# A change to a kernel

A Trainium2 kernel in raw Bass. Each change is traced through the code before it is run; then its result is given, and at the end why.

## The inputs

From the reference program:

~~~python
D_MODEL = 2048
BATCH = 1
SEQ = 512
DEPTH = 1
CHUNK = 64
HEAD_DIM = 64
EPS = 1e-5
A_Q_HEADS = 16
A_KV_HEADS = 4
A_GROUP = A_Q_HEADS // A_KV_HEADS
A_WINDOW = 128
A_PREV_CHUNKS = A_WINDOW // CHUNK - 1
A_WIDTH = A_Q_HEADS * HEAD_DIM
A_KV_WIDTH = A_KV_HEADS * HEAD_DIM
B_HEADS = 16
B_PREV_CHUNKS = 8
B_REL_CLIP = 256
B_WIDTH = B_HEADS * HEAD_DIM
IN_WIDTH = A_WIDTH + 2 * A_KV_WIDTH + 3 * B_WIDTH
D_FF = 4 * D_MODEL
NEG_INF = -1e30
kernel_name = "gated_chunk_hybrid_swa_relbias_encoder"
_drawn_inputs = setup_inputs
def setup_inputs(seed: int = 0) -> dict:
    key = jax.random.key(seed)
    ks = jax.random.split(key, 16)
    f32 = jnp.float32
    def w(k, shape, fan_in):
        return jax.random.normal(k, shape, f32) * (fan_in ** -0.5)
    return {
        "x": jax.random.normal(ks[0], (BATCH, SEQ, D_MODEL), f32),
        "norm_mix_g": 1.0 + 0.05 * jax.random.normal(ks[1], (DEPTH, D_MODEL), f32),
        "w_in": w(ks[2], (DEPTH, D_MODEL, IN_WIDTH), D_MODEL),
        "a_sinks": 0.5 * jax.random.normal(ks[3], (DEPTH, A_KV_HEADS, A_GROUP), f32),
        "b_rel_bias": 0.1 * jax.random.normal(ks[4], (DEPTH, B_HEADS, 2 * B_REL_CLIP + 1), f32),
        "w_branch_a": w(ks[5], (DEPTH, A_WIDTH, D_MODEL), A_WIDTH),
        "w_branch_b": w(ks[6], (DEPTH, B_WIDTH, D_MODEL), B_WIDTH),
        "w_gate": w(ks[7], (DEPTH, D_MODEL, 2 * D_MODEL), D_MODEL),
        "w_out": w(ks[8], (DEPTH, D_MODEL, D_MODEL), D_MODEL),
        "norm_mlp_g": 1.0 + 0.05 * jax.random.normal(ks[9], (DEPTH, D_MODEL), f32),
        "w_mlp_in": w(ks[10], (DEPTH, D_MODEL, D_FF), D_MODEL),
        "w_mlp_out": w(ks[11], (DEPTH, D_FF, D_MODEL), D_FF),
        "norm_final_g": 1.0 + 0.05 * jax.random.normal(ks[12], (D_MODEL,), f32),
    }
def setup_inputs(seed=0):
    import zlib
    import numpy as np
    out = dict(_drawn_inputs(seed))
    spreads = {}
    factors = {'norm_mix_g': 4.055, 'a_sinks': 52.776, 'b_rel_bias': 8.0, 'norm_mlp_g': 2.921}
    for name, (base, spread) in spreads.items():
        noise = np.random.default_rng([zlib.crc32(name.encode()), seed]).standard_normal(out[name].shape)
        drawn = base * np.exp(spread * noise) if base else spread * noise
        out[name] = __import__('jax').numpy.asarray(drawn.astype(out[name].dtype))
    for name, factor in factors.items():
        out[name] = (out[name] * factor).astype(out[name].dtype)
    return out
~~~

## The kernel

This version passes the check below. Parts that the changes do not touch are left out, as marked.

~~~python
from contextlib import ExitStack
import numpy as np
import concourse.bass as bass
from concourse import mybir
F32 = mybir.dt.float32
F32R = mybir.dt.float32r
ALU = mybir.AluOpType
ACT = mybir.ActivationFunctionType
AX = mybir.AxisListType
P = 128
D = 2048
SEQ = 512
CHUNK = 64
DH = 64
A_HEADS, A_KV, B_HEADS = 16, 4, 16
HEADS = A_HEADS + B_HEADS
A_WIDTH, A_KVW, B_WIDTH = A_HEADS * DH, A_KV * DH, B_HEADS * DH
REL = 256
D_FF = 4 * D
EPS = 1e-5
MASKED = -1e30
LOWEST = -3.0e38
KB = D // P
TT = SEQ // P
CB = 256
KU = 4
QC = 512
LAND, SPLIT = 4, 2
KP = KB // 2
FORMS = 7
SUBS = D_FF // CB
UP_UNITS = 4 * SUBS
IN_TURN = ((0, 0), (0, 1), (1, 0), (1, 1), (0, 2), (0, 3), (1, 2), (1, 3))
UP_ORDER = (list(IN_TURN) + [(s, v) for s in range(2, SUBS - 2) for v in range(4)]
            + [(SUBS - 2 + s, v) for s, v in IN_TURN])
UP_FORM = (0, 3, 5, 1, 4, 2, 6)
CHUNKS = SUBS // 4
STEPS = 2 * CHUNKS
PIECES = 2 * FORMS
RING, RAW_SLOTS, FORM_SLOTS = 4, 12, 10
QUARTERS = (0, 2, 1, 3)
BLOCK_OF, SUM_OF = {0: 0, 3: 3, 5: 2}, {1: 0, 4: 1, 2: 2, 6: 3}
FORM_ORDER = (6, 1, 4, 0, 2, 3, 5)
FORMS_AT = {7: (6,), 8: (1,), 10: (4,), 11: (0,), 12: (2,), 13: (3, 5)}
ADDED = (None, (1, 1, 0), (0, 1, 1), (0, 0, 0), (1, 1, 1), (0, 1, 0), (1, 0, 0))
STRIP = 512
REL_ROW = 640
BLOCKS = ([("k", "a", 0), ("v", "a", 0), ("q", "a", 0), ("q", "a", 1), ("k", "b", 0), ("q", "a", 2),
# ... lines 49 to 55 left out
SCORES_AT = [13 + 2 * k for k in range(16)] + [46, 48, 51, 53, 56, 59, 62, 65, 68, 71, 74, 76, 78, 81, 83, 85]
TURN_AT = [n + 1 for n in SCORES_AT]
PV_AT = [n + 2 for n in SCORES_AT]
PV_AT[28] = 81
def block_no(kind, mixer, index):
    return BLOCKS.index((kind, mixer, index))
def ready_count(c):
    return sum(kind != "g" for kind, _, _ in BLOCKS[:c + 1])
def slot_of(mixer, g):
    return 1 if mixer == "a" else g % 2
def up_place(s, v):
    return UP_ORDER.index((s, v))
def form_places():
    now, spare, places = list(range(FORMS)), list(range(FORMS, FORM_SLOTS)), []
    for _ in range(CHUNKS):
        places.append(now)
        now, spare = [spare[0], now[0], now[1], spare[1], now[2], now[3], spare[2]], now[4:]
    return places
def form_count(c, f):
    return FORMS * c + (FORM_ORDER.index(f) if c else f) + 1
def head_tiles(h):
    out, at = [], 0
    for t in range(TT):
        first = max(0, t - 1) if h < A_HEADS else 0
        n = (t - first + 1) * P
        if h < A_HEADS:
            bank, col = ((4, 0), (4, P), (5, 0), (5, 2 * P))[t]
        else:
            bank, col = ((4, 0), (4, P), (5, 0), (6, 0))[t]
        out.append((first, n, bank, col, at))
        at += n
    return out
def bank_end(h, t):
    tiles = head_tiles(h)
    return max(i for i in range(TT) if tiles[i][2] == tiles[t][2]) + 1
PV_BANK = 7
PROBS = sum(n for _, n, _, _, _ in head_tiles(HEADS - 1))
def build(nc, x, w_in, a_sinks, b_rel_bias, w_branch_a, w_branch_b, w_gate, w_out,
          norm_final_g, x_features, norm_gains, identity_in, alibi_in, up_units, down_blocks, out):
    rel_rows = nc.dram_tensor("rel_rows", (B_HEADS, REL_ROW), F32, kind="Internal").ap()
    hidden_rows = nc.dram_tensor("hidden_rows", (CHUNKS, 4, P, 4, CB), F32, kind="Internal").ap()
    down_totals = nc.dram_tensor("down_totals", (CHUNKS, 2, 4, P, 4, QC), F32, kind="Internal").ap()
# ... lines 98 to 100 left out
    def rows(w):
        return w[0].rearrange("(k p) n -> p k n", p=P)
    win, wga, wba, wbb = rows(w_in), rows(w_gate), rows(w_branch_a), rows(w_branch_b)
    wout = rows(w_out)
    with ExitStack() as ctx:
        def sb(name, shape, dt=F32, into=ctx):
            return into.enter_context(nc.sbuf_tensor(name, shape, dt))
        def sem(name):
            return ctx.enter_context(nc.semaphore(name))
        bank = ctx.enter_context(nc.psum_tensor("bank", [P, 8, 512], F32))
# ... lines 111 to 198 left out
        up_raw = [up_raw01[:, 0], up_raw01[:, 1], up_raw2[:]]
# ... lines 200 to 216 left out
        rel_table = side[0:B_HEADS, D:D + REL_ROW]
        def v_part(s, part):
            return v_parts[:, s, :, :, part * DH:(part + 1) * DH].rearrange("p t h d -> p (t h) d")
        def block_parts(c):
# ... lines 221 to 258 left out
        unit_used = sem("unit_used")
# ... lines 260 to 291 left out
        up_landed = [sem(f"up_landed{k}") for k in range(3)]
        up_summed = sem("up_summed")
# ... lines 294 to 306 left out
        totals_copied = sem("totals_copied")
        totals_added = sem("totals_added")
# ... lines 309 to 323 left out
        NBR = D // CB
        SQUARED_X = 4 * 2
        SQUARED_H = 4 * TT
        WARM_UP = 16
        SPREAD_BANK = 6
        def quad_of(i):
            return 4 * ((i + 1) % 2)
        def up_bank(s):
            return 4 * ((s + 1) % 2)
        def up_products(s, j0, j1, step=1):
            group = bank[:, up_bank(s):up_bank(s) + 4, :].rearrange("p b (h n) -> p (b h) n", n=CB)
            return group[:, j0:j1:step, :]
        def down_bank(m, j):
            return (((6, 0)[m % 2]), 2, 4, (6, 0)[m % 2], 4, 2, 4)[j]
        def raw_of(i):
            return down_raw[i % RAW_SLOTS].rearrange("p k n -> p (k n)")
        block = ctx.enter_context(nc.Block())
        @block.sync
        def _(sp):
            def load(b, u, src, width):
                s = u % LAND
                if not (isinstance(b, int) and b == 0):
                    sp.wait_ge(unit_lo, 4 * b + (u - LAND + 1))
                dst = landing[:, s, :].rearrange("p (k n) -> p k n", n=width)
                sp.dma_start(dst, src).then_inc(unit_landed[s], 16)
            def load_block(b, w, col, units=4):
                for u in range(units):
                    load(b, u, w[:, KU * u:KU * (u + 1), bass.ds(col, CB)], CB)
            def strip(h):
                if h >= 2:
                    sp.wait_ge(biased, TT * (h - 1))
                if h < A_HEADS:
                    sp.dma_start(strips[:, h % 2, 0:2 * P], alibi_in[h]).then_inc(strip_landed[h % 2], 16)
                else:
                    if h == A_HEADS:
                        sp.wait_ge(rel_stored, 16)
                    row = bass.AP(rel_rows.tensor, (h - A_HEADS) * REL_ROW, [[1, P], [1, STRIP]])
                    sp.dma_start(strips[:, h % 2, :], row).then_inc(strip_landed[h % 2], 16)
            def load_x(k0, k1, landed):
                sp.dma_start(feat[:, k0:k1, :], x_blocks[:, k0:k1, :]).then_inc(landed, 16)
# ... lines 364 to 394 left out
            def load_branches(b, nb):
                for u in range(2):
                    load(b, u, wba[:, KU * u:KU * (u + 1), bass.ds(nb * CB, CB)], CB)
                for u in range(2):
                    load(b, 2 + u, wbb[:, KU * u:KU * (u + 1), bass.ds(nb * CB, CB)], CB)
# ... lines 400 to 416 left out
            def store_hidden(s):
                sp.wait_ge(hidden_ready, s + 1)
                sp.dma_start(hidden_rows[s // 4, :, :, s % 4, :].rearrange("b p n -> p b n"), hidden_out[:])\
                    .then_inc(hidden_stored, 16)
            for n, (s, v) in enumerate(UP_ORDER):
                if n < 2:
                    sp.wait_ge(unit_lo, 4 * B4 - 2 + 2 * n)
                elif n == 2:
                    sp.wait_ge(unit_used, 4 * B4)
                else:
                    sp.wait_ge(up_lo_done, n - 2)
                sp.dma_start(up_raw[n % 3][:, 0:4, :].rearrange("p b n -> p (b n)"), up_units[s, v])\
                    .then_inc(up_landed[n % 3], 16)
                if n >= 6 and UP_ORDER[n - 6][1] == 3 and UP_ORDER[n - 6][0] < SUBS - 2:
                    store_hidden(UP_ORDER[n - 6][0])
            def load_raw(i):
                m, j, h = i // PIECES, i % PIECES // 2, i % 2
                src = down_blocks[m // 2, m % 2, BLOCK_OF[j]] if j in BLOCK_OF else down_totals[m // 2, m % 2, SUM_OF[j]]
                sp.dma_start(down_raw[i % RAW_SLOTS], src[:, 2 * h:2 * h + 2, :]).then_inc(down_landed[i % RAW_SLOTS], 16)
            def load_hidden(c, b, dst):
                sp.dma_start(dst, hidden_rows[c, b]).then_inc(blocks_landed[b], 16)
            sp.wait_ge(up_used, UP_UNITS - 4)
            sp.wait_ge(hidden_stored, 16 * 4)
            load_hidden(0, 2, token_block[:])
            load_hidden(0, 3, raw_form[places[0][6]])
            load_hidden(0, 0, raw_form[places[0][0]])
            load_hidden(0, 1, raw_form[places[0][3]])
            sp.wait_ge(up_lo_done, UP_UNITS - 1)
            sp.wait_ge(totals_added, 16 * 4 * STEPS)
            load_raw(0)
            load_raw(1)
            sp.wait_ge(up_lo_done, UP_UNITS)
            load_raw(2)
            load_raw(3)
            sp.wait_ge(up_used, UP_UNITS)
            for i in range(4, 8):
                load_raw(i)
# ... lines 454 to 480 left out
        def _(act):
            def split(b, u):
                act.wait_ge(unit_landed[u % LAND], 16 * b + 16)
                if not (isinstance(b, int) and 4 * b + u < SPLIT):
                    act.wait_ge(unit_used, 4 * b + (u - SPLIT + 1))
                nc.scalar.activation(w_hi[:, u % SPLIT, :], landing[:, u % LAND, :], ACT.Copy).then_inc(unit_hi, 1)
            def norm_block(i):
                if i == 0:
                    act.wait_ge(x_start_landed, 16)
                elif i == 2 or i % 4 == 0:
                    act.wait_ge(x_landed[i // 4], 16)
                nc.scalar.activation(xn_hi[:, i, :], feat[:, i, :], ACT.Copy,
                                     scale=gains[:, 0, i:i + 1]).then_inc(norm_hi, 1)
            def roots(t0, t1, count):
                act.wait_ge(var_ready, count)
                nc.scalar.activation(stat[:, 2, t0:t1], stat[:, 1, t0:t1], ACT.Sqrt).then_inc(root_ready, 1)
            def rms_to_all():
                act.wait_ge(row_made, 1)
                nc.scalar.activation(rms_row[:], bank[:, SPREAD_BANK, :], ACT.Copy).then_inc(row_ready, 1)
            def evacuate(c):
# ... lines 501 to 515 left out
                src, hi, _ = block_parts(c)
                nc.scalar.activation(hi, src, ACT.Copy).then_inc(proj_hi, 1)
            def exponentials(h):
                act.wait_ge(max_ready, h + 1)
                if h < A_HEADS:
                    nc.scalar.activation(sink_exp[:], neg_max[:], ACT.Exp, bias=sinks[:, h:h + 1])
                for t, (_, n, _, _, at) in enumerate(head_tiles(h)):
                    nc.scalar.activation(probs[:, at:at + n], probs[:, at:at + n], ACT.Exp,
                                         bias=neg_max[:, t:t + 1], accum_out=row_sum[:, t:t + 1])\
                        .then_inc(exp_done, 1)
            def turned_probs(h):
                for t, (first, n, bk, col, _) in enumerate(head_tiles(h)):
                    act.wait_ge(pt_done, TT * h + bank_end(h, t))
                    nc.scalar.activation(pt_hi[:, t, first * P:first * P + n], bank[:, bk, col:col + n], ACT.Copy)\
                        .then_inc(pt_hi_done, 1)
            def attended(h):
                act.wait_ge(pv_done, h + 1)
                o = (h % 2) * DH
                if h >= 2:
                    act.wait_ge(att_ready, h - 1)
                nc.scalar.activation(from_v_lo[o:o + DH, :], bank[DH:P, PV_BANK, :], ACT.Copy)\
                    .then_inc(att_lo, 1)
            def stage(n):
                if n in PV_AT:
                    attended(PV_AT.index(n))
                if n in SCORES_AT:
                    exponentials(SCORES_AT.index(n))
                if n in TURN_AT:
                    turned_probs(TURN_AT.index(n))
                if n % KU == 0:
                    evacuate(n // KU - 1)
# ... lines 547 to 576 left out
            def outputs_hi(groups):
                for g in groups:
                    if g == KB // 2 - 1:
                        act.wait_ge(att_ready, HEADS)
                    nc.scalar.activation(at_hi[:, 2 * g:2 * g + 2, :], feat[:, 2 * g:2 * g + 2, :], ACT.Copy)\
                        .then_inc(at_hi_done, 1)
# ... lines 583 to 587 left out
            def gates(s, m, nb):
                act.wait_ge(scaled_ready, 2 * nb + (m + 1 + N_BLOCKS1 - 4))
                nc.scalar.activation(gate[:, s, m], gate[:, s, m], ACT.Sigmoid).then_inc(gate_ready, 1)
# ... lines 591 to 610 left out
            def merged_part(nb):
                act.wait_ge(merged, nb + 1)
                nc.scalar.activation(xn_hi[:, 2 * nb:2 * nb + 2, :], feat[:, 2 * nb:2 * nb + 2, :], ACT.Copy)\
                    .then_inc(merged_hi, 1)
# ... lines 615 to 622 left out
            def form_high(kp):
                act.wait_ge(form_summed, 4 if kp < 4 else 8 if kp < 6 else 11)
                nc.scalar.activation(form_hi[kp], form_raw[kp][:, 0:FORMS, :], ACT.Copy).then_inc(form_hi_done, 1)
# ... lines 626 to 632 left out
            def up_high(n):
                act.wait_ge(up_summed, 3 * n + 3)
                if n == 0:
                    act.wait_ge(unit_used, 4 * (B3 + 6) + 4)
                elif n == 1:
                    act.wait_ge(unit_used, 4 * B4)
                else:
                    act.wait_ge(up_used, n - 1)
                nc.scalar.activation(up_hi[n % 2], up_raw[n % 3][:, 1:8, :], ACT.Copy).then_inc(up_hi_done, 1)
            def first_product(s):
                act.wait_ge(up_used, up_place(s, 3) + 1)
                if s >= 2:
                    act.wait_ge(mixed, 5 * (s - 2) + 1)
                nc.scalar.activation(first_term[:, s % 2, :], up_products(s, 0, 1)[:, 0, :], ACT.Copy)\
                    .then_inc(first_copied, 1)
            def sum_squares(k):
                act.wait_ge(tile_added, 4 * TT)
                if k:
                    act.wait_ge(squared, SQUARED_X + k)
                t, q = k % TT, k // TT
                nc.scalar.activation(unused_squares[:], x_tok[:, t, q * QC:(q + 1) * QC], ACT.Square,
                                     accum_out=squares[:, t, q:q + 1]).then_inc(squared, 1)
# ... lines 655 to 663 left out
            def form_split_hi(c, f):
                if f in (0, 3, 6):
                    act.wait_ge(blocks_landed[(0, 1, 3)[f // 3]], 16 * (c + 1))
                else:
                    act.wait_ge(block_summed, 4 * c + {1: 1, 2: 2, 4: 3, 5: 4}[f])
                k = places[c][f]
                nc.scalar.activation(split_form[k][:, 1], raw_form[k], ACT.Copy).then_inc(split_form_hi, 1)
            def piece_high(i):
                act.wait_ge(down_landed[i % RAW_SLOTS], 16 * (i // RAW_SLOTS) + 16)
                if i == 0:
                    act.wait_ge(up_used, UP_UNITS - 1)
                elif i < RING:
                    act.wait_ge(up_used, UP_UNITS)
                else:
                    act.wait_ge(piece_used, i - RING + 1)
                nc.scalar.activation(ring[i % RING][:, 0, :], raw_of(i), ACT.Copy).then_inc(piece_hi, 1)
            def final_squares(q, t, k):
                if k >= 4:
                    act.wait_ge(squared, SQUARED_X + SQUARED_H + k - 3)
                nc.scalar.activation(unused_down[:, k % 4, :], x_tok[:, t, q * QC:(q + 1) * QC], ACT.Square,
                                     accum_out=squares[:, t, q:q + 1]).then_inc(squared, 1)
            for i in range(PIECES * STEPS):
# ... lines 686 to 688 left out
                if i == 1:
                    act.wait_ge(up_used, UP_UNITS)
                    first_product(SUBS - 1)
                piece_high(i)
# ... lines 693 to 695 left out
                if m == STEPS - 1 and p >= 3 and p < 7:
                    if p == 3:
                        act.wait_ge(evacuated, PIECES * (STEPS - 1))
                    for k in (2 * p - 6, 2 * p - 5):
                        final_squares((0, 2)[k // 4], k % 4, k)
# ... lines 701 to 713 left out
            def final_scale(t0, group, left):
                roots(t0, t0 + 2, 2 + group)
                act.wait_ge(inverse_ready, 2 + group)
                act.wait_ge(gained, 3 + group)
                for t in (t0, t0 + 1):
                    part = x_tok[:, t, 0:D // 2] if left else x_tok[:, t, D // 2:D]
                    nc.scalar.activation(part, part, ACT.Copy, scale=stat[:, 5, t:t + 1]).then_inc(act_scaled, 1)
            final_scale(0, 0, True)
            act.wait_ge(evacuated, ends + 13)
# ... lines 723 to 727 left out
        def _(dve):
            steps = [0]
            def step(ins):
                steps[0] += 1
                ins.then_inc(stat_step, 1)
                dve.wait_ge(stat_step, steps[0])
            def split(b, u):
                dve.wait_ge(unit_hi, 4 * b + (u + 1))
                s = u % SPLIT
                nc.vector.tensor_tensor(w_lo[:, s, :], landing[:, u % LAND, :], w_hi[:, s, :].bitcast(F32),
                                        ALU.subtract).then_inc(unit_lo, 1)
            def inverse_rms(t0, t1, squares_count, roots_count):
                dve.wait_ge(squared, squares_count)
                total, v, root, r, a, c = (stat[:, k, t0:t1] for k in range(6))
                step(nc.vector.tensor_reduce(total, squares[:, t0:t1, :], AX.X, ALU.add))
                nc.vector.tensor_scalar(v, total, 1.0 / D, EPS, ALU.mult, ALU.add).then_inc(var_ready, 1)
                dve.wait_ge(root_ready, roots_count)
                step(nc.vector.reciprocal(r, root))
# ... lines 746 to 751 left out
            def to_rows(t_inverse):
                shape = [P, TT, P]
                nc.vector.tensor_tensor(rms_diagonal, identity[:].unsqueeze(1).broadcast_to(shape),
                                        t_inverse.unsqueeze(2).broadcast_to(shape), ALU.mult)\
                    .then_inc(diagonal_ready, 1)
            def norm_block(i):
                dve.wait_ge(norm_hi, i + 1)
                nc.vector.scalar_tensor_tensor(out=xn_lo[:, i, :], in0=feat[:, i, :],
                                               scalar=gains[:, 0, i:i + 1], in1=xn_hi[:, i, :].bitcast(F32),
                                               op0=ALU.mult, op1=ALU.subtract).then_inc(norm_lo, 1)
            def by_token(blocks):
                return rms_row[:].unsqueeze(1).broadcast_to([P, blocks, SEQ])
            def scale_block(c):
                kind, mixer, i = BLOCKS[c]
                dve.wait_ge(unit_used, KU * (c + 1))
                if c == 0:
                    dve.wait_ge(row_ready, 1)
# ... lines 769 to 792 left out
            def block_lo(c):
                if BLOCKS[c][0] == "g":
                    return
                dve.wait_ge(proj_hi, ready_count(c))
                src, hi, lo = block_parts(c)
                nc.vector.tensor_tensor(lo, src, hi.bitcast(F32), ALU.subtract).then_inc(proj_ready, 1)
            def biased_scores(h):
                s = h % 2
# ... lines 801 to 807 left out
                for t, (_, n, bk, col, at) in enumerate(head_tiles(h)):
                    part = strips[:, s, 0:n]
                    reverse = bass.AP(part.tensor, part.offset + n - 1, [part.ap[0], [-1, n]])
                    nc.vector.tensor_tensor_reduce(
                        out=probs[:, at:at + n], in0=bank[:, bk, col:col + n], in1=reverse, scale=1.0,
                        scalar=LOWEST, op0=ALU.add, op1=ALU.max, accum_out=row_max[:, t:t + 1]).then_inc(biased, 1)
                dve.wait_ge(biased, TT * (h + 1))
                if h < A_HEADS:
# ... lines 816 to 819 left out
            def attended(h):
                dve.wait_ge(att_lo, h + 1)
                o = (h % 2) * DH
                nc.vector.tensor_tensor(feat[o:o + DH, h // 2, :], bank[0:DH, PV_BANK, :],
                                        from_v_lo[o:o + DH, :], ALU.add).then_inc(att_ready, 1)
            sum_steps = [0]
            def normalise(h):
                dve.wait_ge(exp_done, TT * (h + 1))
                if h < A_HEADS:
                    sum_steps[0] += 1
                    nc.vector.tensor_tensor(row_max[:], row_sum[:], sink_exp[:], ALU.add).then_inc(sum_step, 1)
                    dve.wait_ge(sum_step, sum_steps[0])
                sum_steps[0] += 1
                nc.vector.reciprocal(row_inv[:], row_max[:] if h < A_HEADS else row_sum[:]).then_inc(sum_step, 1)
                dve.wait_ge(sum_step, sum_steps[0])
                for t, (_, n, _, _, at) in enumerate(head_tiles(h)):
                    nc.vector.tensor_scalar(probs[:, at:at + n], probs[:, at:at + n], row_inv[:, t:t + 1], None,
                                            ALU.mult).then_inc(probs_ready, 1)
            def turned_probs(h):
                for t, (first, n, bk, col, _) in enumerate(head_tiles(h)):
                    dve.wait_ge(pt_hi_done, TT * h + bank_end(h, t))
                    nc.vector.tensor_tensor(pt_lo[:, t, first * P:first * P + n], bank[:, bk, col:col + n],
                                            pt_hi[:, t, first * P:first * P + n].bitcast(F32), ALU.subtract)\
                        .then_inc(pt_lo_done, 1)
# ... lines 844 to 860 left out
            for t in range(TT):
# ... lines 862 to 864 left out
                for g in (2, 3):
# ... lines 866 to 868 left out
                    nc.vector.tensor_tensor_reduce(
                        out=probs[:, (g - 2) * QC:(g - 1) * QC], in0=part, in1=part, scale=1.0, scalar=0.0,
                        op0=ALU.mult, op1=ALU.add, accum_out=squares[:, t, g:g + 1]).then_inc(others_squared, 1)
            dve.wait_ge(others_squared, 2 * TT)
            dve.wait_ge(sinks_landed, 16)
# ... lines 874 to 907 left out
            def scaled_a(b, s, nb):
                dve.wait_ge(unit_used, 4 * b + 2)
                dve.wait_ge(gate_ready, 2 * nb + 2)
                nc.vector.tensor_tensor(feat[:, bass.ds(2 * nb, 2), :], gate[:, s, 0], bank[:, 0:2, :], ALU.mult)\
                    .then_inc(branch_a, 1)
            def merge_b(b, s, nb):
                dve.wait_ge(unit_used, 4 * b + 4)
                nc.vector.tensor_tensor(gate[:, s, 1], gate[:, s, 1], bank[:, 2:4, :], ALU.mult)\
                    .then_inc(branch_b, 1)
                dve.wait_ge(branch_a, nb + 1)
                dve.wait_ge(branch_b, nb + 1)
                nc.vector.tensor_tensor(feat[:, bass.ds(2 * nb, 2), :], feat[:, bass.ds(2 * nb, 2), :],
                                        gate[:, s, 1], ALU.add).then_inc(merged, 1)
            def gate_logits(b, s, m, nb):
                dve.wait_ge(unit_used, 4 * b + 4)
                dve.wait_ge(merged, nb - 1)
                nc.vector.tensor_tensor(gate[:, s, m], bank[:, 2 * m:2 * m + 2, :], by_token(2), ALU.mult)\
                    .then_inc(scaled_ready, 1)
# ... lines 926 to 949 left out
            def merged_part(nb):
                dve.wait_ge(merged_hi, nb + 1)
                nc.vector.tensor_tensor(xn_lo[:, 2 * nb:2 * nb + 2, :], feat[:, 2 * nb:2 * nb + 2, :],
                                        xn_hi[:, 2 * nb:2 * nb + 2, :].bitcast(F32), ALU.subtract)\
                    .then_inc(merged_lo, 1)
# ... lines 955 to 967 left out
            def residual(i):
                cols = slice(QUARTERS[i] * QC, (QUARTERS[i] + 1) * QC)
                dve.wait_ge(x2_landed[QUARTERS[i]], 16)
                for t in range(TT):
                    if t < TT - 1:
                        dve.wait_ge(tile_done, (TT - 1) * i + t + 1)
                    else:
                        dve.wait_ge(unit_used, 4 * (B3 + 2 * i) + 8)
                    nc.vector.tensor_tensor(x_tok[:, t, cols], x_tok[:, t, cols], bank[:, quad_of(i) + t, :],
                                            ALU.add).then_inc(tile_added, 1)
            def form_block(n):
                i = 4 * QUARTERS[n // 4] + n % 4
                slots = slice(0, 8, 7) if i < KP else slice(3, 7, 3)
                dve.wait_ge(turned, n + 1)
                nc.vector.scalar_tensor_tensor(
                    out=form_raw[i % KP][:, slots, :],
                    in0=bank[:, quad_of(n // 4) + n % 4, :].rearrange("p (h n) -> p h n", h=2),
                    scalar=gains[:, 1, i:i + 1], in1=rms_row[:].rearrange("p (h n) -> p h n", h=2),
                    op0=ALU.mult, op1=ALU.mult).then_inc(block_raw, 1)
            def form_sums(k0, k1, before):
                dve.wait_ge(block_raw, 12 + k1)
                dve.wait_ge(form_summed, 5)
                def form(f):
                    return form_raw_b[:, k0:k1, f, :]
                nc.vector.tensor_tensor(form(1), form(7), form(6), ALU.subtract).then_inc(form_summed, 1)
                nc.vector.scalar_tensor_tensor(out=form(2), in0=form(4), scalar=-1.0, in1=form(6), op0=ALU.mult,
                                               op1=ALU.subtract).then_inc(form_summed, 1)
                dve.wait_ge(form_summed, before + 2)
                nc.vector.tensor_tensor(form(5), form(3), form(2), ALU.add).then_inc(form_summed, 1)
            def form_low(kp):
                dve.wait_ge(form_hi_done, kp + 1)
                nc.vector.tensor_tensor(form_lo[kp], form_raw[kp][:, 0:FORMS, :], form_hi[kp].bitcast(F32),
                                        ALU.subtract).then_inc(form_lo_done, 1)
            for i in range(4):
                for u in range(8):
                    split(B3 + 2 * i + u // 4, u % 4)
                    if i == 0 and u == 1:
                        merge_b(B2_END + 1, 1, NBR - 1)
                        merged_part(NBR - 1)
                    if i > 0 and u == 1:
                        residual(i - 1)
                    if i > 0 and u in (5, 6):
                        for k in (0, 1):
                            form_block(4 * (i - 1) + 2 * (u - 5) + k)
                    if i == 3 and u in (3, 4, 5, 7):
                        form_low((3, 4, 5, 7).index(u))
            def up_low(n):
                dve.wait_ge(up_hi_done, n + 1)
                nc.vector.tensor_tensor(up_lo[n % 2], up_raw[n % 3][:, 1:8, :], up_hi[n % 2].bitcast(F32),
                                        ALU.subtract).then_inc(up_lo_done, 1)
            def mixed_products(s):
                done = 5 * s
                dve.wait_ge(up_used, up_place(s, 3) + 1)
                dve.wait_ge(first_copied, s + 1)
                if s:
                    dve.wait_ge(hidden_ready, s)
                q1 = first_term[:, s % 2:s % 2 + 1, :].broadcast_to([P, 2, CB])
                fifth, seventh = up_products(s, 3, 4), up_products(s, 4, 5)
                nc.vector.tensor_tensor(mix[:, 0:5:4, :], up_products(s, 1, 6, 4), q1, ALU.add).then_inc(mixed, 1)
                dve.wait_ge(mixed, done + 1)
                nc.vector.tensor_tensor(mix[:, 5:6, :], fifth, mix[:, 4:5, :], ALU.subtract).then_inc(mixed, 1)
                nc.vector.tensor_tensor(mix[:, 6:7, :], seventh, mix[:, 4:5, :], ALU.add).then_inc(mixed, 1)
                dve.wait_ge(mixed, done + 3)
                nc.vector.tensor_tensor(mix[:, 1:3, :], up_products(s, 2, 7, 4), mix[:, 5:7, :], ALU.add)\
                    .then_inc(mixed, 1)
            def fourth_block(s):
                nc.vector.tensor_tensor(mix[:, 3:4, :], up_products(s, 3, 4), mix[:, 6:7, :], ALU.subtract)\
                    .then_inc(mixed, 1)
            def hidden(s):
                dve.wait_ge(mixed, 5 * s + 5)
                if s:
                    dve.wait_ge(hidden_stored, 16 * s)
                nc.vector.scalar_tensor_tensor(out=hidden_out[:], in0=mix[:, 0:4, :], scalar=0.0, in1=mix[:, 0:4, :],
                                               op0=ALU.max, op1=ALU.mult).then_inc(hidden_ready, 1)
            def token_scales():
                dve.wait_ge(squared, SQUARED_X + SQUARED_H)
                total, v, both, square = (stat[:, k, :] for k in (0, 1, 2, 4))
                first_rms = stat[:, 5, :]
                step(nc.vector.tensor_reduce(total, squares[:], AX.X, ALU.add))
                step(nc.vector.tensor_scalar(v, total, 1.0 / D, EPS, ALU.mult, ALU.add))
                step(nc.vector.tensor_tensor(square, first_rms, first_rms, ALU.mult))
                step(nc.vector.tensor_tensor(both, square, v, ALU.mult))
                step(nc.vector.reciprocal(scale[:, 0, :], both))
                nc.vector.tensor_scalar(scale[:, 1, :], scale[:, 0, :], -1.0, None, ALU.mult).then_inc(scale_ready, 1)
            up_low(0)
            residual(3)
            up_low(1)
            for k in range(12, 16):
                form_block(k)
            for n in range(2, UP_UNITS):
                up_low(n)
                if n == 2:
                    form_sums(0, 2, 5)
                    form_sums(2, 4, 8)
                if n in (3, 4):
                    for kp in (2 * n - 2, 2 * n - 1):
                        form_low(kp)
                if UP_ORDER[n - 2][1] == 3:
                    mixed_products(UP_ORDER[n - 2][0])
                if n > 2 and UP_ORDER[n - 3][1] == 3:
                    fourth_block(UP_ORDER[n - 3][0])
                    hidden(UP_ORDER[n - 3][0])
                if n == 28:
                    token_scales()
            def form_split_lo(c, f):
                dve.wait_ge(split_form_hi, form_count(c, f))
                dve.wait_ge(block_summed, 4 * c + (3, 2, 4, 4, 3, 4, 1)[f])
                k = places[c][f]
                nc.vector.tensor_tensor(split_form[k][:, 0], raw_form[k], split_form[k][:, 1].bitcast(F32),
                                        ALU.subtract).then_inc(split_form_lo, 1)
            def piece_low(i):
                dve.wait_ge(piece_hi, i + 1)
                part = ring[i % RING]
                nc.vector.tensor_tensor(part[:, 1, :], raw_of(i), part[:, 0, :].bitcast(F32), ALU.subtract)\
                    .then_inc(piece_lo, 1)
            def add_product(m, j):
                n = m % 2
                dve.wait_ge(piece_used, PIECES * m + 2 * j + 2)
                if m == 0 and j == 1:
                    dve.wait_ge(tile_added, 4 * TT)
                    dve.wait_ge(scale_ready, 1)
                if j in (4, 5):
                    dve.wait_ge(evacuated, PIECES * m + 2 * (j - 3) + 2)
                elif m >= 2:
                    dve.wait_ge(evacuated, PIECES * (m - 1))
                if m >= STEPS - 2 and j == 1:
                    dve.wait_ge(corrected, 6 * (m - STEPS + 3))
                for t in range(2):
                    src = bank[:, down_bank(m, j) + t, :]
                    if j == 0 and m < 2:
                        ins = nc.vector.tensor_copy(first_sum[:, n, t, :], src)
                    elif j == 0:
                        ins = nc.vector.tensor_tensor(first_sum[:, n, t, :], first_sum[:, n, t, :], src, ALU.add)
                    else:
                        row, half, minus = ADDED[j]
# ... lines 1103 to 1107 left out
            def add_first_sum(m):
                n = m % 2
                dve.wait_ge(evacuated, PIECES * m + 2)
                for row, half, minus in ((0, 1, 1), (1, 0, 0), (1, 1, 1)):
                    for t in range(2):
                        dst = x_tok[:, 2 * row + t, half * D // 2 + n * QC:half * D // 2 + (n + 1) * QC]
                        nc.vector.scalar_tensor_tensor(
                            out=dst, in0=first_sum[:, n, t, :], scalar=scale[:, minus, 2 * row + t:2 * row + t + 1],
                            in1=dst, op0=ALU.mult, op1=ALU.add).then_inc(corrected, 1)
            def times_gain(q, t0, t1, count):
                dve.wait_ge(squared, SQUARED_X + SQUARED_H + count)
                h = x_tok[:, t0:t1, q * QC:(q + 1) * QC]
                gain = gain_row[:, q * QC:(q + 1) * QC].unsqueeze(1).broadcast_to([P, t1 - t0, QC])
                nc.vector.tensor_tensor(h, h, gain, ALU.mult).then_inc(gained, 1)
# ... lines 1122 to 1147 left out
            def final_scale(t, done, last):
                c = stat[:, 5, t:t + 1]
                whole, end = x_tok[:, t, done * QC:(done + 1) * QC], x_tok[:, t, last * QC:(last + 1) * QC]
                nc.vector.tensor_scalar(whole, whole, c, None, ALU.mult)
                nc.vector.scalar_tensor_tensor(out=end, in0=end, scalar=c, in1=gain_row[:, last * QC:(last + 1) * QC],
                                               op0=ALU.mult, op1=ALU.mult).then_inc(dve_scaled, 1)
            times_gain(1, 0, 2, 10)
            add_product(STEPS - 1, 5)
            times_gain(3, 2, 4, 12)
            inverse_rms(0, 2, SQUARED_X + SQUARED_H + 14, 2)
            dve.wait_ge(gained, 2)
            final_scale(0, 2, 3)
            add_product(STEPS - 1, 6)
            final_scale(1, 2, 3)
            inverse_rms(2, 4, SQUARED_X + SQUARED_H + 16, 3)
            dve.wait_ge(evacuated, PIECES * STEPS)
            final_scale(2, 0, 1)
            final_scale(3, 0, 1)
        @block.gpsimd
        def _(pool):
            def add(out, a, b):
                return nc.gpsimd.tensor_tensor(out, a, b, ALU.add)
            def subtract(out, a, b):
                return nc.gpsimd.tensor_tensor(out, a, b, ALU.subtract)
            def form_sums():
                pool.wait_ge(block_raw, 8)
                def form(f):
                    return form_raw_a[:, :, f, :]
                subtract(form(1), form(7), form(6)).then_inc(form_summed, 1)
                subtract(form(4), form(0), form(7)).then_inc(form_summed, 1)
                pool.wait_ge(form_summed, 1)
                subtract(form(2), form(1), form(0)).then_inc(form_summed, 1)
                pool.wait_ge(form_summed, 3)
                add(form(5), form(3), form(2)).then_inc(form_summed, 1)
                pool.wait_ge(block_raw, 12)
                subtract(form_raw_b[:, :, 4, :], form_raw_b[:, :, 0, :], form_raw_b[:, :, 7, :]).then_inc(form_summed, 1)
            def up_sums(n):
                pool.wait_ge(up_landed[n % 3], 16 * (n // 3) + 16)
                raw = up_raw[n % 3]
                add(raw[:, 4:6, :], raw[:, 1:4:2, :], raw[:, 0:1, :].broadcast_to([P, 2, CB])).then_inc(up_summed, 1)
                pool.wait_ge(up_summed, 3 * n + 1)
                add(raw[:, 6, :], raw[:, 4, :], raw[:, 3, :]).then_inc(up_summed, 1)
                pool.wait_ge(up_summed, 3 * n + 2)
                add(raw[:, 7, :], raw[:, 6, :], raw[:, 2, :]).then_inc(up_summed, 1)
            def totals(m, part):
                blocks, sums = down_blocks[m // 2, m % 2], down_totals[m // 2, m % 2]
                def copied(src, dst):
                    pool.dma_start(dst, src).then_inc(totals_copied, 16)
                def added(src, dst):
                    pool.dma_start(dst, src, accum_op=ALU.add, max_dma_last_dim=8192).then_inc(totals_added, 16)
                if part == 0:
                    copied(blocks[0], sums[0])
                    copied(blocks[1], sums[1])
                elif part == 1:
                    pool.wait_ge(totals_copied, 16 * (4 * m + 2))
                    added(blocks[1], sums[0])
                    added(blocks[2], sums[1])
                elif part == 2:
                    pool.wait_ge(totals_added, 16 * (4 * m + 2))
                    copied(sums[0], sums[2])
                elif part == 3:
                    pool.wait_ge(totals_copied, 16 * (4 * m + 3))
                    added(blocks[2], sums[2])
                elif part == 4:
                    pool.wait_ge(totals_added, 16 * (4 * m + 3))
                    copied(sums[2], sums[3])
                else:
                    pool.wait_ge(totals_copied, 16 * (4 * m + 4))
                    added(blocks[3], sums[3])
            for m in range(STEPS):
                pool.wait_ge(unit_used, 12 + 10 * m)
                for part in range(6):
                    totals(m, part)
            form_sums()
            for n in range(UP_UNITS):
                up_sums(n)
            def block_sum(c, f):
                k = places[c]
                if f == 1:
                    pool.wait_ge(blocks_landed[2], 16 * c + 16)
                    pool.wait_ge(blocks_landed[3], 16 * c + 16)
                    ins = subtract(raw_form[k[1]], token_block[:], raw_form[k[6]])
                elif f == 2:
                    pool.wait_ge(blocks_landed[0], 16 * c + 16)
                    pool.wait_ge(block_summed, 4 * c + 1)
                    ins = subtract(raw_form[k[2]], raw_form[k[1]], raw_form[k[0]])
                elif f == 4:
                    ins = subtract(raw_form[k[4]], raw_form[k[0]], token_block[:])
                else:
                    pool.wait_ge(blocks_landed[1], 16 * c + 16)
                    pool.wait_ge(block_summed, 4 * c + 2)
                    ins = add(raw_form[k[5]], raw_form[k[3]], raw_form[k[2]])
                ins.then_inc(block_summed, 1)
            def next_sum(m, f, products):
                if m % 2 == 1 and m < STEPS - 1:
                    pool.wait_ge(piece_used, PIECES * m + 2 * products)
                    block_sum(m // 2 + 1, f)
            for f in (1, 2, 4, 5):
                block_sum(0, f)
            for m in range(STEPS):
                for products, f in enumerate((1, 2, 4, 5)):
                    next_sum(m, f, products + 1)
        @block.tensor
        def _(pe):
            def product(dst, a_hi, a_lo, b_hi, b_lo, start, stop, **kw):
                nc.tensor.matmul(dst, a_hi, b_hi, start=start, stop=False, **kw)
                nc.tensor.matmul(dst, a_hi, b_lo, start=False, stop=False, **kw)
                return nc.tensor.matmul(dst, a_lo, b_hi, start=False, stop=stop, **kw)
            def turn(i, k):
                for t in range(TT):
                    ins = nc.tensor.transpose(bank[:, quad_of(i) + k, t * P:(t + 1) * P],
                                              x_tok[:, t, QUARTERS[i] * QC + k * P:QUARTERS[i] * QC + (k + 1) * P],
                                              identity[:])
                ins.then_inc(turned, 1)
            def spread_rms():
                pe.wait_ge(ones_ready, 1)
                pe.wait_ge(diagonal_ready, 1)
                nc.tensor.matmul(bank[:, SPREAD_BANK, :], ones, rms_diagonal.rearrange("p t n -> p (t n)"),
                                 start=True, stop=True).then_inc(row_made, 1)
            def first_block():
                for u in range(KU):
# ... lines 1269 to 1272 left out
                    for k in range(KU):
                        i = KU * u + k
                        pe.wait_ge(norm_lo, i + 1)
                        for nb in range(2):
                            cols = slice(nb * P, (nb + 1) * P)
                            ins = product(bank[:, nb, :], wh[:, k, cols], wl[:, k, cols], xn_hi[:, i, :],
                                          xn_lo[:, i, :], i == 0, i == KB - 1)
                    ins.then_inc(unit_used, 1)
            def features(b, u, pair, k0, first, last, x_hi, x_lo):
                pe.wait_ge(unit_lo, 4 * b + (u + 1))
                s = u % SPLIT
                wh = w_hi[:, s, :].rearrange("p (k n) -> p k n", n=CB)
                wl = w_lo[:, s, :].rearrange("p (k n) -> p k n", n=CB)
                for nb in range(2):
                    for k in range(KU):
                        cols = slice(nb * P, (nb + 1) * P)
                        ins = product(bank[:, pair + nb, :], wh[:, k, cols], wl[:, k, cols],
                                      x_hi[:, k0 + k, :], x_lo[:, k0 + k, :],
                                      first and k == 0, last and k == KU - 1)
                ins.then_inc(unit_used, 1)
            def values(b, u, pair):
                pe.wait_ge(unit_lo, 4 * b + (u + 1))
# ... lines 1295 to 1297 left out
                for k in range(KU):
                    for t in range(TT):
# ... lines 1300 to 1302 left out
                        ins = product(dst, xn_hi[:, kb, cols], xn_lo[:, kb, cols], wh[:, k, :], wl[:, k, :],
                                      kb == 0 and t % 2 == 0, kb == KB - 1, skip_group_check=True)
                ins.then_inc(unit_used, 1)
            def scores(h):
                mixer, g = ("a", h // 4) if h < A_HEADS else ("b", (h - A_HEADS) // 4)
# ... lines 1308 to 1322 left out
            def turn_probs(h):
                if h == 0:
                    pe.wait_ge(const_landed, 16)
                for t, (_, n, bk, col, at) in enumerate(head_tiles(h)):
                    pe.wait_ge(probs_ready, TT * h + t + 1)
                    for k in range(n // P):
                        ins = nc.tensor.transpose(bank[:, bk, col + k * P:col + (k + 1) * P],
                                                  probs[:, at + k * P:at + (k + 1) * P], identity[:])
                    ins.then_inc(pt_done, 1)
# ... lines 1332 to 1369 left out
            def branches(b, nb):
                pe.wait_ge(scaled_ready, 2 * nb + (N_BLOCKS1 - 1))
                for u in range(2):
                    pe.wait_ge(at_lo_done, 2 * u + 2)
                    features(b, u, 0, KU * u, u == 0, u == 1, at_hi, at_lo)
                pe.wait_ge(scaled_ready, 2 * nb + N_BLOCKS1)
                for u in range(2):
                    pe.wait_ge(at_lo_done, 2 * u + 6)
                    features(b, 2 + u, 2, KB // 2 + KU * u, u == 0, u == 1, at_hi, at_lo)
            def gate_block(b, pair, left):
                pe.wait_ge(branch_b if pair else branch_a, left)
                for u in range(4):
                    features(b, u, 2 * pair, KU * u, u == 0, u == 3, xn_hi, xn_lo)
# ... lines 1383 to 1396 left out
            def quarter(i):
                for u in range(8):
# ... lines 1399 to 1402 left out
                    for k in range(2):
                        kb = 2 * u + k
                        for t in range(TT):
# ... lines 1406 to 1412 left out
                            if kb == KB - 1 and t != TT - 1:
                                ins.then_inc(tile_done, 1)
                    ins.then_inc(unit_used, 1)
                    if u == 3 and i:
                        turn_quarter(i - 1)
            def turn_quarter(i):
                pe.wait_ge(tile_added, TT * (i + 1))
                for k in range(4):
                    turn(i, k)
# ... lines 1422 to 1474 left out
def last_scores_before_q(mixer, i):
    if mixer == "a":
        return 4 * (i - 1) if i >= 2 else 0
    return A_HEADS if i == 0 else A_HEADS if i == 1 else A_HEADS + 4 * (i - 1)
_INS = ["x", "w_in", "a_sinks", "b_rel_bias", "w_branch_a", "w_branch_b", "w_gate",
        "w_out", "norm_final_g"]
def alibi_strips():
    slopes = (2.0 ** (-8.0 * np.arange(1, A_HEADS + 1) / A_HEADS)).astype(np.float32)
    r, v = np.arange(P)[:, None], np.arange(2 * P)[None, :]
    dist = np.abs(r + v - (P - 1)).astype(np.float32)
    key_chunk = (2 * P - 1 - v) // CHUNK
    query_chunk = 2 + r // CHUNK
    seen = (key_chunk <= query_chunk) & (key_chunk >= query_chunk - 1)
    return np.where(seen[None], -slopes[:, None, None] * dist[None], np.float32(MASKED)).astype(np.float32)
def kernel(**inputs):
# ... lines 1490 to 1499 left out
    down_blocks = np.stack([w_down[:, :, k, :, n].transpose(0, 3, 2, 1, 4) for k, n in ((0, 0), (0, 1), (1, 1), (1, 0))],
                           axis=2)
    others = {"x_features": inputs["x"][0].T, "norm_gains": norm_gains, "identity": np.eye(P, dtype=np.float32), "alibi": alibi_strips(),
              "up_units": up_units, "down_blocks": down_blocks}
    for name in [*_INS, *others]:
        a = np.ascontiguousarray(others[name] if name in others else inputs[name])
        arrays[f"in_{name}"] = a
        args.append(nc.dram_tensor(f"in_{name}", a.shape, _mybir.dt.from_np(a.dtype), kind="ExternalInput").ap())
    args.append(nc.dram_tensor("out_0", (1, SEQ, D), F32, kind="ExternalOutput").ap())
# ... lines 1509 to 1512 left out
~~~

## The check

Each version is built for the chip and then run in the instruction-level simulator with its race detector on. The run must end, and the outputs must be finite and agree with the reference within bounds. A version can fail by a data race, a semaphore race, a deadlock, NaN or inf, wrong values, a read of memory that it has not written, or a refusal by the build. The simulator fills memory that was never written with NaN and refuses most reads of bytes that still belong to an earlier tile.

## Change 1, to the kernel above

~~~diff
--- before.py
+++ after.py
@@ -1011,6 +1011,15 @@
                             form_block(4 * (i - 1) + 2 * (u - 5) + k)
                     if i == 3 and u in (3, 4, 5, 7):
                         form_low((3, 4, 5, 7).index(u))
+            def up_sums(n):
+                dve.wait_ge(up_landed[n % 3], 16 * (n // 3) + 16)
+                raw = up_raw[n % 3]
+                nc.vector.tensor_tensor(raw[:, 4:6, :], raw[:, 1:4:2, :], raw[:, 0:1, :].broadcast_to([P, 2, CB]), ALU.add)\
+                    .then_inc(up_summed, 1)
+                dve.wait_ge(up_summed, 3 * n + 1)
+                nc.vector.tensor_tensor(raw[:, 6, :], raw[:, 4, :], raw[:, 3, :], ALU.add).then_inc(up_summed, 1)
+                dve.wait_ge(up_summed, 3 * n + 2)
+                nc.vector.tensor_tensor(raw[:, 7, :], raw[:, 6, :], raw[:, 2, :], ALU.add).then_inc(up_summed, 1)
             def up_low(n):
                 dve.wait_ge(up_hi_done, n + 1)
                 nc.vector.tensor_tensor(up_lo[n % 2], up_raw[n % 3][:, 1:8, :], up_hi[n % 2].bitcast(F32),
@@ -1049,11 +1058,15 @@
                 step(nc.vector.tensor_tensor(both, square, v, ALU.mult))
                 step(nc.vector.reciprocal(scale[:, 0, :], both))
                 nc.vector.tensor_scalar(scale[:, 1, :], scale[:, 0, :], -1.0, None, ALU.mult).then_inc(scale_ready, 1)
+            up_sums(0)
             up_low(0)
             residual(3)
+            up_sums(1)
             up_low(1)
             for k in range(12, 16):
                 form_block(k)
+            up_sums(2)
+            up_sums(3)
             for n in range(2, UP_UNITS):
                 up_low(n)
                 if n == 2:
@@ -1069,6 +1082,8 @@
                     hidden(UP_ORDER[n - 3][0])
                 if n == 28:
                     token_scales()
+                if n + 2 < UP_UNITS:
+                    up_sums(n + 2)
             def form_split_lo(c, f):
                 dve.wait_ge(split_form_hi, form_count(c, f))
                 dve.wait_ge(block_summed, 4 * c + (3, 2, 4, 4, 3, 4, 1)[f])
@@ -1181,46 +1196,7 @@
                 add(form(5), form(3), form(2)).then_inc(form_summed, 1)
                 pool.wait_ge(block_raw, 12)
                 subtract(form_raw_b[:, :, 4, :], form_raw_b[:, :, 0, :], form_raw_b[:, :, 7, :]).then_inc(form_summed, 1)
-            def up_sums(n):
-                pool.wait_ge(up_landed[n % 3], 16 * (n // 3) + 16)
-                raw = up_raw[n % 3]
-                add(raw[:, 4:6, :], raw[:, 1:4:2, :], raw[:, 0:1, :].broadcast_to([P, 2, CB])).then_inc(up_summed, 1)
-                pool.wait_ge(up_summed, 3 * n + 1)
-                add(raw[:, 6, :], raw[:, 4, :], raw[:, 3, :]).then_inc(up_summed, 1)
-                pool.wait_ge(up_summed, 3 * n + 2)
-                add(raw[:, 7, :], raw[:, 6, :], raw[:, 2, :]).then_inc(up_summed, 1)
-            def totals(m, part):
-                blocks, sums = down_blocks[m // 2, m % 2], down_totals[m // 2, m % 2]
-                def copied(src, dst):
-                    pool.dma_start(dst, src).then_inc(totals_copied, 16)
-                def added(src, dst):
-                    pool.dma_start(dst, src, accum_op=ALU.add, max_dma_last_dim=8192).then_inc(totals_added, 16)
-                if part == 0:
-                    copied(blocks[0], sums[0])
-                    copied(blocks[1], sums[1])
-                elif part == 1:
-                    pool.wait_ge(totals_copied, 16 * (4 * m + 2))
-                    added(blocks[1], sums[0])
-                    added(blocks[2], sums[1])
-                elif part == 2:
-                    pool.wait_ge(totals_added, 16 * (4 * m + 2))
-                    copied(sums[0], sums[2])
-                elif part == 3:
-                    pool.wait_ge(totals_copied, 16 * (4 * m + 3))
-                    added(blocks[2], sums[2])
-                elif part == 4:
-                    pool.wait_ge(totals_added, 16 * (4 * m + 3))
-                    copied(sums[2], sums[3])
-                else:
-                    pool.wait_ge(totals_copied, 16 * (4 * m + 4))
-                    added(blocks[3], sums[3])
-            for m in range(STEPS):
-                pool.wait_ge(unit_used, 12 + 10 * m)
-                for part in range(6):
-                    totals(m, part)
             form_sums()
-            for n in range(UP_UNITS):
-                up_sums(n)
             def block_sum(c, f):
                 k = places[c]
                 if f == 1:
~~~

### Trace

1. The hunks, in order.
- Hunk 1: adds `up_sums(n)` on the Vector queue. It waits on `up_landed[n % 3]`, reads and writes `up_raw[n % 3]` rows 0 to 7, and increments and waits on `up_summed`.
- Hunk 2: calls `up_sums(0)`, `up_sums(1)`, `up_sums(2)`, `up_sums(3)` around `up_low(0)`, `residual(3)`, `up_low(1)` and `form_block(12..15)`.
- Hunk 3: calls `up_sums(n + 2)` at the end of iteration n of the Vector loop, while `n + 2 < UP_UNITS`.
- Hunk 4: removes from the GpSimd queue `up_sums`, the function `totals`, the loop `for m in range(STEPS)` that calls it, and the loop over `up_sums`. It touches `down_totals`, `totals_copied`, `totals_added` and a wait on `unit_used`.

2. Hunk 1, operands. `raw[:, 1:4:2, :]` has rows 1 and 3, shape [128, 2, 256]. `raw[:, 0:1, :].broadcast_to([P, 2, CB])` has the same shape, and so does `raw[:, 4:6, :]`. The other two operations are [128, 256] each. All are F32 in SBUF, with two SBUF inputs from one buffer on the same partitions, so the Trainium skill's condition for a Vector hang (two SBUF inputs starting in different quadrants) is not met. The three operations are legal on this engine.

3. Hunk 1, dependence inside a unit. Is row 4 visible to the second operation? `dve.wait_ge(up_summed, 3 * n + 1)` stands between them: for n = 0 it is 1, for n = 31 it is 94. Row 6 is guarded by `3 * n + 2`. The consumer on ScalarE has `act.wait_ge(up_summed, 3 * n + 3)`. Only one engine now increments `up_summed`, and the Vector queue is a strict FIFO by the Trainium skill, so each count names one set of operations. Closed by these three waits.

4. Hunk 2, first trips. `up_sums(0)` waits `up_landed[0]` at 16. The sync queue issues unit 0 after `sp.wait_ge(unit_lo, 4 * B4 - 2 + 2 * n)` with n = 0. The splits that raise `unit_lo` come from `split(B3 + 2 * i + u // 4, u % 4)` for i up to 3, which stand earlier on the Vector queue. `B4` is defined in lines left out, but the same load fed `up_high(0)` and thus `up_low(0)` at this same place, so the Vector queue already stood behind it here. No new cycle.

5. `up_sums(1)` stands after `residual(3)`. Unit 1 needs `unit_lo` 4 * B4, again raised by earlier splits. `up_low(1)` follows and needs `up_hi_done` 2, which needs `up_summed` 6, raised just before. Closed.

6. `up_sums(2)` and `up_sums(3)` stand before `up_low(2)`. Could `up_sums(3)` wait on work behind itself? Unit 3 loads into slot 0 after `sp.wait_ge(up_lo_done, n - 2)`, that is 1, raised by `up_low(0)`. Unit 2 waits `unit_used` 4 * B4, raised by TensorE for its weight units; the splits for those are already issued. `form_block(12..15)` waits `turned` up to 16, and `turned` for the last quarter waits `tile_added` 16 from `residual(3)`, which is earlier. The answer is no.

7. Hunk 3, middle trip. `UP_UNITS` is 4 * 32 = 128. At n = 60, `up_sums(62)` uses slot 62 % 3 = 2 and waits `up_landed[2]` at 16 * 20 + 16 = 336. The load of unit 62 waits `up_lo_done` 60, raised by `up_low(59)`, one iteration earlier. At iteration 60, `up_low(60)` needs `up_summed` 183 from `up_sums(60)`, called in iteration 58. Slot 2 held unit 59 before; its last Vector reader is `up_low(59)`, its ScalarE reader `up_high(59)` completed before `up_low(59)` could start. No race on the slot.

8. Hunk 3, the sync queue's stores. Could `store_hidden` block a load that `up_sums` needs? `UP_ORDER[5]` is (0, 3), so at n = 11 the sync queue, after loading unit 11, waits `hidden_ready` 1. `hidden(0)` is issued in Vector iteration 8, before `up_sums(10)`. Unit 12 is needed in iteration 10, after that. Closed. `mixed_products` in iteration 7 waits `up_used` 6, which needs `up_low(5)`, issued before. Last trip: n = 125 calls `up_sums(127)`, n = 126 and 127 call none, so all 128 units are summed once.

9. Hunk 4, GpSimd after the removal. The queue now begins with `form_sums()`, whose `pool.wait_ge(block_raw, 8)` and `pool.wait_ge(block_raw, 12)` still order it behind the writes by `form_block`. Losing `pool.wait_ge(unit_used, 12 + 10 * m)` exposes nothing there. Then come the `block_sum` calls, which wait `blocks_landed`. These are intact.

10. Hunk 4, the removed `totals`. Who else increments `totals_added`? The removed `added` was `pool.dma_start(dst, src, accum_op=ALU.add, ...).then_inc(totals_added, 16)`. Per m it runs twice in part 1, once in part 3, once in part 5: four times. CHUNKS = 32 // 4 = 8 and STEPS = 16, so the total was 16 * 4 * 16 = 1024.

11. The waiter stays: `sp.wait_ge(totals_added, 16 * 4 * STEPS)` on the sync queue, in lines the diff does not touch. It asks for exactly 1024. No hunk moves the totals to another queue; the added lines contain neither `totals_added` nor a DMA. Because the removed code provided exactly the count awaited, and the hunks are the whole change, the semaphore stays at 0 so far as the printed lines show.

12. Consequences. The sync queue reaches this wait after the four `load_hidden` calls and `sp.wait_ge(up_lo_done, UP_UNITS - 1)`, which step 8 shows can be met. It then never issues `load_raw(0)`. On ScalarE `piece_high(0)` waits `down_landed[0]` at 16 for ever; on the Vector engine `piece_low(0)` waits `piece_hi` 1; `add_product(0, 0)` waits `piece_used` 2. The output is not completed.

13. Would the unwritten `down_totals` be read first? `load_raw(i)` for j in SUM_OF reads `down_totals`, and its content would now be unwritten DRAM. The sum reads begin at `load_raw(2)` (j = 1), which stands behind the blocked wait on the same queue, so that read is not reached in printed code. The hang comes first.

14. Weighing. The moved sums are ordered by waits on every trip examined, with no race found. The deleted DMA block is the sole printed producer of `totals_added`, and its consumer still demands 1024. That fault holds on every schedule, without any timing condition. The forecast is a deadlock: the sync queue stands at the `totals_added` wait, and the engines that need the down-projection pieces stand behind it.

Verdict before the run: it deadlocks (chance of passing: 2 in 100).

### Result

The version deadlocked.

~~~text
DeadlockException: Deadlock detected!
simulate(): machine quiescent with 7 timeline(s) still parked — deadlock:
  The program has branches, so an instruction said to be still to come may never run.
  Core 0: SP is stuck at I-913 (DMACopy, kernel.py:435): totals_added (Sem204) is 0 and must be >= 1024. Nothing found on this core adds to it.
  Core 0: DVE is stuck at I-7148 (TensorTensor, kernel.py:1096): piece_hi (Sem205) is 0 and must be >= 1. ACT I-3200 (Activation, kernel.py:679) would add 1, but comes 1 instruction after I-3199, where ACT is stuck; 223 more instructions would add to it.
  Core 0: PL is stuck at I-8305 (EventSemaphore, just before kernel.py:1186): piece_used (Sem207) is 0 and must be >= 16. PE I-19713 (Matmult, kernel.py:1231) would add 1, but comes 12 instructions after I-19701, where PE is stuck; 223 more instructions would add to it.
  Core 0: ACT is stuck at I-3199 (EventSemaphore, just before kernel.py:679): down_landed0 (Sem191) is 0 and must be >= 16. SP I-913 (DMACopy, kernel.py:435) would add 16, but SP is stuck at it; 18 more instructions would add to it.
  Core 0: PE is stuck at I-19701 (EventSemaphore, just before kernel.py:1229): piece_lo (Sem206) is 0 and must be >= 1. DVE I-7148 (TensorTensor, kernel.py:1096) would add 1, but DVE is stuck at it; 223 more instructions would add to it.
~~~

## Trying a fix

Steps 10 to 12 found this fault: hunk 4 deleted `totals` and its loop, the producers of the 1024 that SP's line awaits on `totals_added`. The DVE, PL, ACT and PE lines follow from it. The repair restores that work on the GpSimd queue.

~~~diff
--- before.py
+++ after.py
@@ -1197,4 +1197,33 @@
                 pool.wait_ge(block_raw, 12)
                 subtract(form_raw_b[:, :, 4, :], form_raw_b[:, :, 0, :], form_raw_b[:, :, 7, :]).then_inc(form_summed, 1)
+            def totals(m, part):
+                blocks, sums = down_blocks[m // 2, m % 2], down_totals[m // 2, m % 2]
+                def copied(src, dst):
+                    pool.dma_start(dst, src).then_inc(totals_copied, 16)
+                def added(src, dst):
+                    pool.dma_start(dst, src, accum_op=ALU.add, max_dma_last_dim=8192).then_inc(totals_added, 16)
+                if part == 0:
+                    copied(blocks[0], sums[0])
+                    copied(blocks[1], sums[1])
+                elif part == 1:
+                    pool.wait_ge(totals_copied, 16 * (4 * m + 2))
+                    added(blocks[1], sums[0])
+                    added(blocks[2], sums[1])
+                elif part == 2:
+                    pool.wait_ge(totals_added, 16 * (4 * m + 2))
+                    copied(sums[0], sums[2])
+                elif part == 3:
+                    pool.wait_ge(totals_copied, 16 * (4 * m + 3))
+                    added(blocks[2], sums[2])
+                elif part == 4:
+                    pool.wait_ge(totals_added, 16 * (4 * m + 3))
+                    copied(sums[2], sums[3])
+                else:
+                    pool.wait_ge(totals_copied, 16 * (4 * m + 4))
+                    added(blocks[3], sums[3])
+            for m in range(STEPS):
+                pool.wait_ge(unit_used, 12 + 10 * m)
+                for part in range(6):
+                    totals(m, part)
             form_sums()
             def block_sum(c, f):
~~~

Sixteen trips with four accumulating DMAs each raise `totals_added` to 1024, and their waits are those of the passing version. The last `unit_used` wait, 162, stands before the GpSimd `form_sums()` as before, and the moved sums add nothing that TensorE needs for it. The upward half already ran with the sums on the Vector queue. The remaining risk is a race in the down projection that the deadlock hid; the printed waits on `up_lo_done` and `up_used` cover the first loads into the reused raw buffers. Chance of passing: 95 in 100.

The patched version passed the check.

The run confirms that the GpSimd totals and the Vector `up_sums` pass together; the patched version was not run on a chip. The patch cures the fault: the awaited DMAs themselves return, on their old queue with their old waits. It gives up only the deletion of the totals, and the moved sums stay. The forecast that the waits on `up_lo_done` and `up_used` cover the raw buffers is partly a guess, since the layout of `down_raw` is left out.

## Why change 1 failed

The rule is in the code, and the run confirms it: a wait for a count needs increments that reach it. Before the change, four accumulating DMAs in each of 16 steps supplied the count that `load_raw(0)` stands behind. The restored DMAs also fill the DRAM that `load_raw` reads for j in `SUM_OF`; had only the wait been dropped and the DMAs left out, those reads would find nothing written (not run). A chip would hang too (not run), since no instruction raises the semaphore; the Trainium skill's page on debugging hangs lists unsatisfiable semaphore waits among the usual causes.

The trace in hindsight. The forecast was right, by the true cause. Steps 10 and 11 decided it, and both hold. The patched version keeps the Vector `up_sums`, and its pass agrees with the orderings that steps 2 to 8 argued. The unwritten read of step 13 was not reached in the failing run, and the patched version lacks it because `totals` writes `down_totals` and `load_raw` stands behind the wait for those writes. Steps 4 and 6 leaned on `B4` and the `quarter` body, which are partly or wholly left out; the run bears both out.

To carry over. When a change moves one function off an engine's queue, list every other function and loop deleted beside it, and for each semaphore they raised recount whether the remaining increments still reach every remaining wait.
